# A change to a kernel

A Trainium2 kernel in raw Bass. Each change is traced through the code before it is run; then its result is given, and at the end why.

## The inputs

From the reference program:

~~~python
D_MODEL = 1024
BATCH = 1
SEQ = 512
DEPTH = 1
CHUNK = 64
N_META = 16
EPS = 1e-6
POOL_GROUPS = 4
POOL_WINDOWS = (2, 4, 8, 16)
POOL_WIDTH = D_MODEL // 4
POOL_GDIM = POOL_WIDTH // POOL_GROUPS
CONV_WIDTH = D_MODEL // 4
CONV_KSIZE = 31
FOX_HEADS = 8
FOX_HEAD_DIM = 64
FOX_WIDTH = FOX_HEADS * FOX_HEAD_DIM
Q_BLOCK = 128
N_BRANCH = 3
IN_SPLITS = (POOL_WIDTH, CONV_WIDTH, CONV_WIDTH, FOX_WIDTH, FOX_WIDTH, FOX_WIDTH, FOX_HEADS, N_BRANCH * D_MODEL)
N_IN = sum(IN_SPLITS)
N_GROUPS = 4
EXPERTS_PER_GROUP = 4
N_EXPERTS = N_GROUPS * EXPERTS_PER_GROUP
TOP_K = 2
EXPERT_HIDDEN = D_MODEL // 4
DEPTH_2 = 2
HEAD_DIM = 64
N_HEADS = D_MODEL // HEAD_DIM
A_KV_HEADS = 4
CMP_BLOCK = 32
CMP_STRIDE = 16
CMP_HIDDEN = 256
SEL_BLOCK = 64
N_SELECT = 16
WINDOW_A = 512
QUERY_BLOCK = 128
B_KV_HEADS = 2
WINDOW_B = 128
N_A_LAYERS = max(1, DEPTH_2 // 2)
D_FF = 2816
CONV_WIDTH_2 = 3
ROPE_THETA = 10000.0
NEG = -1e30
FORCE = 1e6
A_IN_COLS = sum(A_SPLIT)
def setup_inputs(seed=0):
    out = dict(first_inputs(seed))
    for name, value in second_inputs(seed + 1).items():
        if name != "x":
            out[name + "_2"] = value
    return out
def setup_inputs(seed=0):
    import zlib
    import numpy as np
    out = dict(_drawn_inputs(seed))
    spreads = {}
    factors = {'pool_b': 4.098,
     'conv_b': 4.715,
     'conv_ln_g': 3.561,
     'conv_ln_b': 4.772,
     'router_g_b': 3.297,
     'router_e_b': 8.0,
     'norm_attn_2': 7.506,
     'norm_ffn_2': 2.764,
     'kv_norm_2': 8.0,
     'b_sinks_2': 20.997,
     'ffn_conv_b_2': 2.81,
     'final_norm_2': 8.075}
    for name, (base, spread) in spreads.items():
        noise = np.random.default_rng([zlib.crc32(name.encode()), seed]).standard_normal(out[name].shape)
        drawn = base * np.exp(spread * noise) if base else spread * noise
        out[name] = jnp.asarray(drawn.astype(out[name].dtype))
    for name, factor in factors.items():
        out[name] = (out[name] * factor).astype(out[name].dtype)
    return out
~~~

## The kernel

This version passes the check below. Parts that the changes do not touch are left out, as marked.

~~~python
from contextlib import ExitStack
import numpy as np
import concourse.bass as bass
from concourse import mybir
F32 = mybir.dt.float32
F32R = mybir.dt.float32r
ALU = mybir.AluOpType
ACT = mybir.ActivationFunctionType
AX = mybir.AxisListType.X
P = 128
D = 1024
C = D // P
SEQ, META = 512, 16
T1, T2 = SEQ + META, SEQ
HALF = T1 // 2
QT = SEQ // P
HD = 64
EPS = 1e-6
NEG = -1e30
KC = 8
# ... lines 21 to 24 left out
N_EXP, EXP_HID = 16, 256
NH, A_G, B_G = 16, 4, 2
CMP_B, CMP_S, CMP_HID = 32, 16, 256
NC = SEQ // CMP_S - CMP_B // CMP_S + 1
WIN_B = 128
DFF = 2816
FC = DFF // P
SCALE = HD ** -0.5
# ... lines 33 to 39 left out
U = {}
N_UNITS = 0
for _name, _count in PARTS:
    U[_name] = N_UNITS
    N_UNITS += _count
SLOTS = 4
AHEAD = 3
# ... lines 47 to 55 left out
VECS = [("norm1", 8), ("norm2", 8), ("final1", 8), ("attn0", 8), ("ffn0", 8), ("kv", 8), ("attn1", 8), ("ffn1", 8),
        ("final2", 8), ("pool_b", 2), ("pool_s", 2), ("conv_b", 2), ("ln_g", 2), ("ln_b", 2), ("conv_w", 2 * KS),
        ("bforget", 1), ("fw0", 2 * FC * 4), ("fw1", 2 * FC * 4), ("sink", NH), ("rbias", N_GRP + N_EXP),
# ... lines 59 to 65 left out
CONSTS = [("ident", P), ("ones", P), ("rot", P), ("causal", P), ("band", 2 * P), ("poolw", 2 * P),
          ("cosq", SEQ), ("sinq", SEQ), ("cosc", NC), ("sinc", NC), ("cmask", QT * NC), ("w2k", 4 * P), ("w2v", 2 * HD),
          ("before", P)]
C0 = {}
N_CONST = 0
for _name, _count in CONSTS:
    C0[_name] = N_CONST
# ... lines 73 to 80 stand in the diff
for _name, _count in STAGES:
    R[_name] = N_RES
    N_RES += _count
PAIRS = 4
STAGED = [("ot1", 4), ("merge", 48), ("wo1", 8), ("cmp", 2), ("rope2", 24), ("wo2", 8), ("ffn0_in", 2 * FC),
          ("ffn0_out", 8), ("q3", 16), ("k3", 2), ("wo3", 8), ("ffn1_in", 2 * FC), ("ffn1_out", 8)]
E0 = {}
N_EV = 0
for _name, _count in STAGED:
    E0[_name] = N_EV
    N_EV += _count
EV_SLOTS = 4
# ... lines 93 to 113 left out
STEPS = [(_x, _kt) for _x, (_b, _half) in enumerate(BLOCKS) for _kt in range(QT if _b else 1)]
LAST = [max(_i for _i, (_y, _kt) in enumerate(STEPS) if _y == _x) for _x in range(len(BLOCKS))]
# ... lines 116 to 119 left out
def max_column(half, b):
    return (HD if half == 0 else 0) + (2 if b == 0 else b - 1)
def mask_column(half):
    return (HD if half == 0 else 0) + 32
# ... lines 124 to 130 stand in the diff
    L0[_name] = N_ALONE
    N_ALONE += _count
X0 = {"n1": 0, "n2": C, "na0": 2 * C, "nf0": 3 * C, "na1": 4 * C, "kv": 5 * C, "nf_1": 6 * C}
HID0 = {"pool": 0, "conv": 2, "merge": 4, "ffn0": 12, "ffn1": 12 + FC}
SQ0 = {"n1": 0, "ln": C, "n2": C + 2, "nf1": 2 * C + 2, "nf0": 3 * C + 2, "na1": 4 * C + 2, "nf_1": 5 * C + 2, "nfin": 6 * C + 2}
SUMS = {"n1": 2, "ln": 2, "n2": 2, "nf1": 2, "nf0": 2, "na1": 2, "nf_1": 2, "nfin": 2}
S0 = {_name: sum(list(SUMS.values())[:_i]) for _i, _name in enumerate(SUMS)}
ADD0 = {_name: _i * (C - 2) for _i, _name in enumerate(("n1", "n2", "nf0", "na1", "nf_1", "nfin"))}
# ... lines 139 to 145 left out
def splits(n, late=False):
    return n + 1 - (CMP_UNITS if late or isinstance(n, int) and n >= U["cmp"] + CMP_UNITS else 0)
def whole_unit(n):
    return U["cmp"] <= n < U["cmp"] + CMP_UNITS
def hidden_done(c):
    return M_HID if c == 0 else 6 * c + 2
def output_done(c):
    return M_UNITS if c == CELLS - 1 else 6 * c + 10
def hidden_result(c):
    return R["cells"] + (2 * c - 1 if c else 0)
# ... lines 156 to 161 stand in the diff
        def sb(name, shape, dt=F32):
            return ctx.enter_context(nc.sbuf_tensor(name, shape, dt))
        def sem(name):
            return ctx.enter_context(nc.semaphore(name))
        arena_at = (nc.sbuf_base + 31) // 32 * 32
        sb("arena", [P, 2 * FC * SEQ])
        HIDH = nc.alloc_sbuf_tensor_at("hid_hi", [P, FC * SEQ], F32R, offset=arena_at)
        HIDL = nc.alloc_sbuf_tensor_at("hid_lo", [P, FC * SEQ], F32R, offset=arena_at + FC * SEQ * 4)
# ... lines 170 to 179 left out
        EV = sb("staged", [P, EV_SLOTS, 2 + T1])
# ... lines 181 to 195 left out
        WALK = sb("cell_walk", [P, 2, CELLS + 1], mybir.dt.int32)
# ... lines 197 to 313 left out
        V3 = over("v3", [P, QT, P])
# ... lines 315 to 318 left out
        VFM = over("v_feature_major", [P, SEQ])
# ... lines 320 to 333 left out
        lin_free = sem("lin_free")
        ev_used = sem("ev_used")
        y_ready = sem("y_ready")
        hi_ready = sem("hi_ready")
        x_ready = sem("x_ready")
# ... lines 339 to 345 left out
        sq_used = sem("sq_used")
        act_asked = sem("act_asked")
        act_done = sem("act_done")
        dve_step = sem("dve_step")
# ... lines 350 to 355 stand in the diff
        mask_ready = sem("mask_ready")
        masked = sem("masked")
        sum_inverted = sem("sum_inverted")
        weigh_ready = sem("weigh_ready")
# ... lines 360 to 428 left out
        def pair(r):
            return PS[:, 2 * (r % PAIRS):2 * (r % PAIRS) + 2, :]
        def halves(ap):
            return ap.rearrange("p (a n) -> p a n", a=2)
        def staged(e, width, shift=2):
            return EV[:, e % EV_SLOTS, shift:shift + width]
# ... lines 435 to 503 left out
        def turning_order(count):
            order = [(0, False)]
# ... lines 506 to 530 left out
        def _(sp):
# ... lines 532 to 544 left out
            for m in range(M_HID):
                sp.wait_ge(unit_used, U["kc"] + m + 1 - SLOTS)
                sp.dma_start(moe_slot("raw", m), experts[m, :, :]).then_inc(m_loaded[m], 16)
            sp.wait_ge(walk_ready, 1)
            sp.wait_ge(lin_done, L0["xt"] + 2 * QT)
            for c in range(1, CELLS):
                before = sp.value_load(WALK[0:1, 1, c - 1:c], min_val=0, max_val=6 * (N_EXP - 1))
# ... lines 552 to 595 left out
        def _(pool):
# ... lines 597 to 603 left out
            pool.wait_ge(lin_done, L0["gath"] + C)
            for k in range(TILES):
                pool.memset(Y[:, k, :], 0.0).then_inc(y_zeroed, 1)
            pool.wait_ge(lin_done, L0["scat"] + C)
            pool.memset(VV[:, :, :, :, HD:2 * HD].rearrange("p b g t n -> p (b g t) n"), 1.0).then_inc(ones_set, 1)
            pool.memset(VC[:, :, HD:2 * HD], 1.0).then_inc(ones_set, 1)
            pool.wait_ge(unit_used, U["wo2"])
# ... lines 611 to 616 left out
        def _(pe):
# ... lines 618 to 632 left out
            def unit(n, slot, r, rslot, t, src, ready=None, chunks=range(KC), first=True, last=True, ends=True, late=False, marks=True):
                pe.wait_ge(split_ready, splits(n, late))
                if first:
                    take_pair(r)
                chunks = list(chunks)
                for j, k in enumerate(chunks):
                    if ready is not None:
                        pe.wait_ge(ready[0], ready[1] + (j + 1) * (ready[2] if len(ready) > 2 else 1))
                    hi, lo = src(j)
                    mm = three(out_of(rslot, t), slot, k, moving_of(hi, lo, t), first and j == 0, last and j == len(chunks) - 1)
                if marks:
                    mm.then_inc(unit_used if ends else lin_done, 1)
            def two_units(n, r, t, src, ready):
# ... lines 646 to 648 left out
                for k in range(KC):
                    pe.wait_ge(ready[0], ready[1] + k + 1)
# ... lines 651 to 655 left out
            def x_of(t):
                return lambda k: (XH[:, k, T1 - t:T1], XL[:, k, T1 - t:T1])
            def turn(r, source, t):
                take_pair(r)
                tiles = token_tiles1() if t == T1 else [(P * i, 0, P * i, P) for i in range(QT)]
                for first, bank, col, rows in tiles:
                    mm = pe.transpose(pair(r)[0:rows, bank, col:col + P], source[:, first:first + rows], ident)
                mm.then_inc(lin_done, 1)
            def token_units(n0, r0, count, t, src, spare0, scaled0=None):
                for x, (c, turned_) in enumerate(turning_order(count)):
                    r = r0 + x
                    if turned_:
                        if scaled0 is None:
                            pe.wait_ge(lin_free, r0 + turning_order(count).index((c, False)) + 1)
                        else:
                            pe.wait_ge(scaled, scaled0 + c + 1)
                        turn(r, spare(spare0 + c, t), t)
                    else:
                        unit(n0 + c, (n0 + c) % SLOTS, r, r % PAIRS, t, src)
            def norm_sum(stage, r, t, chunks=C):
                take_pair(r)
                for c in range(chunks):
                    s = SQ0[stage] + c
                    pe.wait_ge(sq_ready, s + 1)
                    for o, a in ((0, 0), (1, HALF)) if t == T1 else ((0, 0),):
                        w = HALF if t == T1 else T2
                        mm = pe.matmul(pair(r)[:, o, 0:w], const("ones"), SQ[:, s % 2, a:a + w],
                                       start=c == 0, stop=c == chunks - 1, skip_group_check=True)
                    mm.then_inc(sq_used, 1)
# ... lines 685 to 706 stand in the diff
                def step(i, n):
                    if exists(kind, i, n):
                        a = number(kind, i, n)
                        q = queries(kind, n)
                        k, keys = keys_of(kind, i, n)
                        if n % (body // 2) == 0:
                            pe.wait_ge(q_staged, at(i, 2, 2 * Q0[kind] + 1 + n // (body // 2)))
# ... lines 714 to 744 left out
                    if exists(kind, i, n - lag - 1) and not (meta and exists(kind, i, n - lag)):
# ... lines 746 to 750 left out
                        def output(c, m, j, first, last):
                            _, width, src, tile = key_tiles(kind, m)[j]
# ... lines 753 to 779 left out
            def residual(name, t, src, ready):
                n0, r0 = U[name], R[name]
                for c in range(C):
                    unit(n0 + c, (n0 + c) % SLOTS, r0 + c, (r0 + c) % PAIRS, t, src, None if c else ready)
            def gathered_sum(stage, t):
                take_pair(R[stage])
                for x in range(2):
                    if x == 0:
                        pe.wait_ge(sq_added, ADD0[stage] + C - 2)
                    else:
                        pe.wait_ge(sq_ready, SQ0[stage] + C)
                    for o, a in ((0, 0), (1, HALF)) if t == T1 else ((0, 0),):
                        w = HALF if t == T1 else T2
                        mm = pe.matmul(pair(R[stage])[:, o, 0:w], const("ones"), SQ[:, x, a:a + w],
                                       start=x == 0, stop=x == 1, skip_group_check=True)
                    mm.then_inc(sq_used, 1)
# ... lines 796 to 798 left out
            def ffn(layer, norm):
                n0, r0 = U[f"ffn{layer}_in"], R[f"ffn{layer}_in"]
# ... lines 801 to 807 left out
                n0, r0 = U[f"ffn{layer}_out"], R[f"ffn{layer}_out"]
                with pe.Fori(0, 2) as i:
                    for j in range(4):
                        for part in range(3):
                            m = 3 * j + part
                            pe.wait_ge(hid_ready, HID0[f"ffn{layer}"] + min(FC, (part + 1) * KC))
# ... lines 814 to 847 left out
            with pe.Fori(0, 4) as i:
                for m in range(2):
# ... lines 850 to 853 left out
                    pe.wait_ge(ev_used, E0["merge"])
# ... lines 855 to 965 left out
            for o, sums in enumerate((SQ[:, 0, 0:T2], TS[:, 2, 0:T2])):
                pe.matmul(pair(R["nf1"])[:, o, 0:T2], const("ones"), sums, start=True, stop=True).then_inc(sq_used, 1)
# ... lines 968 to 1075 left out
            def spread_share(p, b):
# ... lines 1077 to 1081 left out
                elif b == 1:
# ... lines 1083 to 1087 left out
                for part, share in enumerate((SHAREH, SHAREL)):
                    mm = pe.matmul(spread_bank(b), CHOOSE[:, b, :], share[:, :], start=part == 0, stop=part == 1)
                mm.then_inc(spread_done, 1)
            def first_maxima(c):
                if c == 6:
                    pe.wait_ge(cmp_keys_hi, 1)
                    find_cmp_max(0)
                if c == 7:
# ... lines 1096 to 1102 stand in the diff
            pe.wait_ge(forms_ready, 1)
            for p in range(PAIRS2):
                for i in range(N_STEPS):
                    scores_turned(p, i)
# ... lines 1107 to 1117 left out
                    elif p:
# ... lines 1119 to 1121 left out
            def late_chunks(c, first, last):
                n, r = U["wo2"] + c, R["wo2"] + c
                if r % PAIRS >= 2:
                    pe.wait_ge(o_kept, PAIRS2 * N_BLOCKS)
                unit(n, n % SLOTS, r, r % PAIRS, T2, lambda k: (o_hi(first + k, T2), o_lo(first + k, T2)), (oa_ready, first), range(first, last),
                     first=first == 0, last=last == C, ends=last == C, marks=last == C)
# ... lines 1128 to 1132 left out
            for c in range(AHEAD):
                late_chunks(c, C - 1, C)
            for c in range(AHEAD, C):
                n, r = U["wo2"] + c, R["wo2"] + c
# ... lines 1137 to 1151 stand in the diff
            residual("wo3", T2, lambda k: (o_hi(k, T2), o_lo(k, T2)), (o_ready, O0["swa"], 2 * QT))
            ffn(1, "nf_1")
            gathered_sum("nfin", T2)
        @block.scalar
        def _(act):
# ... lines 1157 to 1162 left out
            def high_weights(n, i=None, per=0):
                if i is None and n >= N_UNITS:
                    return
                if i is None and n >= U["kc"] and moe_ahead[0]:
                    moe_high(n - U["kc"])
                    return
                if i is None and whole_unit(n):
                    return
                slot, loads = n % SLOTS, 16 * (n // SLOTS + 1)
                act.wait_ge(raw_loaded[slot], loads if i is None else i * (16 * per // SLOTS) + loads)
                act.activation(w_hi[:, slot, :], raw[:, slot, :], ACT.Copy).then_inc(hi_split, 1)
            def by_unit(n):
                act.wait_ge(unit_used, n + 1)
            def alone(l):
                act.wait_ge(lin_done, l + 1)
# ... lines 1178 to 1183 left out
            def stage(rslot, e, eslot, t, func=ACT.Copy, back=EV_SLOTS - 1, **more):
                if not isinstance(e, int) or e - back > 0:
                    act.wait_ge(ev_used, e - back)
                evacuate(rslot, EV[:, eslot, 2:2 + t], t, func, **more)
            def squares(stage_, src, ready, count=C):
                for c in range(count):
                    s = SQ0[stage_] + c
                    if ready is not None:
                        act.wait_ge(ready[0], ready[1] + c + 1)
                    if s >= 2:
                        act.wait_ge(sq_used, S0[stage_] + c - 1)
# ... lines 1195 to 1200 left out
            def root(stage_, r, t, width):
                act.wait_ge(sq_used, S0[stage_] + SUMS[stage_])
# ... lines 1203 to 1273 left out
            def turned_outputs(stage_, count, t):
                for c in range(count):
                    r, e = R[stage_] + c, E0[stage_] + c
                    alone(L0[stage_] + c)
                    if e >= EV_SLOTS:
                        act.wait_ge(ev_used, e - (EV_SLOTS - 1))
                    if t == T1:
                        act.activation(staged(e, META), pair(r)[:, 1, 0:META], ACT.Copy)
                    act.activation(staged(e, T2, 2 + t - T2), pair(r)[:, 0, :], ACT.Copy).then_inc(lin_free, 1)
            def residual(name, t, norm, units=1, scaled=False, early=0):
                root_table()
                for c in range(C):
# ... lines 1286 to 1288 left out
                    by_unit(last)
                    stage((R[name] + c) % PAIRS, E0[name] + c, (E0[name] + c) % EV_SLOTS, t)
                    if c < C - early:
                        high_weights(last + AHEAD + early)
                    act.wait_ge(ev_used, E0[name] + c + 1)
# ... lines 1294 to 1296 left out
                    if scaled:
                        act.wait_ge(y_ready, X0[norm] + c + 1)
                        act.activation(XH[:, c, T1 - t:T1], TS[:, c % 2, 0:t], ACT.Copy).then_inc(hi_ready, 1)
            def ffn(layer):
                e0 = E0[f"ffn{layer}_in"]
                with act.Fori(0, FC // 2) as i:
                    for j in range(2):
                        high_weights(U[f"ffn{layer}_in"] + 2 * j + AHEAD, i, 4)
                        act.wait_ge(ev_used, e0 + i * 4 + 2 * j + 1)
# ... lines 1306 to 1328 stand in the diff
            for c in range(C):
                act.wait_ge(x_loaded[c // 2], 16)
                if c > 3:
                    act.wait_ge(sq_added, ADD0["n1"] + c - 3)
                act.activation(first_squares(c), H[:, c, :], ACT.Square).then_inc(sq_ready, 1)
            for n in range(2):
                high_weights(n)
            root("n1", R["n1"], T1, D)
            high_parts(X0["n1"], T1, x_hi(T1))
            for n in range(2, SLOTS):
                high_weights(n)
            r, n = R["in1"], U["pool"]
            for c in range(6):
                by_unit(n + c)
                if c < 2:
                    evacuate((r + c) % PAIRS, apad[:, c, 16:16 + T1], T1)
                elif c < 4:
# ... lines 1346 to 1355 left out
            act.activation(staged(1, T1)[0:FOX_H, :], staged(0, T1)[0:FOX_H, :], ACT.Abs).then_inc(act_step, 1)
            act.wait_ge(act_step, 1)
            act.activation(staged(3, T1)[0:FOX_H, :], staged(1, T1)[0:FOX_H, :], ACT.Exp, scale=-1.0).then_inc(act_step, 1)
# ... lines 1359 to 1389 left out
            for part in range(2):
                act.dma_start(NF[part:part + 1, :, :].bitcast(F32), staged(part, T1)[0:FOX_H, :]).then_inc(rows_moved, 16)
# ... lines 1392 to 1495 left out
            for c in range(C):
# ... lines 1497 to 1500 left out
                act.wait_ge(y_ready, X0["na0"] + c + 1)
                act.activation(XH[:, c, META:T1], TS[:, c % 2, 0:T2], ACT.Copy).then_inc(hi_ready, 1)
            for c in range(4):
                r = R["kc"] + c if c < 2 else R["vc"] + c - 2
                if c == 2:
                    act.wait_ge(sq_used, S0["nf1"] + 2)
                    act.activation(TS[:, 2, 0:T2], pair(R["nf1"])[:, 0, :], ACT.Sqrt, bias=vec("eps"), scale=1.0 / D).then_inc(act_done, 1)
# ... lines 1508 to 1539 left out
            act.wait_ge(ev_used, E0["cmp"])
            act.activation(staged(E0["cmp"], 2 * NC), pair(r + 2)[:, 0, 0:2 * NC], ACT.Copy).then_inc(lin_free, 1)
# ... lines 1542 to 1544 left out
            act.activation(staged(E0["cmp"] + 1, 2 * NC), pair(r + 5)[:, 0, 0:2 * NC], ACT.Copy).then_inc(lin_free, 1)
# ... lines 1546 to 1557 left out
            def queries_high(n):
                act.wait_ge(rope_ready, ROPE0["rope2"] + 4 + n + 1)
                if n >= 2:
                    act.wait_ge(unit_used, U["wo2"])
                    act.wait_ge(rope_ready, ROPE0["rope2"] + 12)
# ... lines 1563 to 1566 left out
            def max_queries_high(n, half):
                if n:
                    act.wait_ge(unit_used, U["wo2"])
# ... lines 1570 to 1572 left out
            def max_to_rows(n, half):
                act.wait_ge(max_turned, n + 1)
                act.activation(QM[n][half][other_rows(half), :], PS[other_rows(half), 7, :], ACT.Copy, scale=-1.0).then_inc(max_rows, 1)
            def cmp_keys_or_more(c):
                if c == 0:
                    act.wait_ge(rope_ready, ROPE0["rope2"])
                    keys_high(lambda rows, half: KC1[rows, half, :, :], lambda rows: KCMP[rows, :, :]).then_inc(cmp_keys_hi, 1)
                if 1 <= c <= 4:
                    b, gp = divmod(c - 1, 2)
                    act.wait_ge(rope_ready, ROPE0["rope2"] + c)
# ... lines 1583 to 1601 left out
            def keep_outputs(p, x):
# ... lines 1603 to 1605 left out
                if p == 0 and x == 0:
                    act.wait_ge(rope_ready, ROPE0["q3"])
# ... lines 1608 to 1627 left out
            for p in range(PAIRS2):
# ... lines 1629 to 1646 left out
                else:
                    high_weights(U["wo2"] + AHEAD)
# ... lines 1649 to 1651 left out
            residual("wo2", T2, "nf0", scaled=True, early=1)
            root("nf0", R["nf0"], T2, D)
            ffn(0)
            root("na1", R["na1"], T2, D)
            def kv_high(c):
                for x in kv_chunks(c):
                    act.wait_ge(y_ready, X0["kv"] + x + 1)
                    act.activation(o_hi(x, T2), TS[:, x % 2, 0:T2], ACT.Copy).then_inc(hi_ready, 1)
            exp_table()
# ... lines 1661 to 1676 stand in the diff
            ffn(1)
            root("nfin", R["nfin"], T2, D)
        @block.vector
        def _(dve):
# ... lines 1681 to 1687 left out
            def low_weights(n, i=None, per=0):
                if i is None and n >= N_UNITS:
                    return
                if i is None and n >= U["kc"] and moe_ahead[0]:
                    moe_low(n - U["kc"])
# ... lines 1693 to 1696 left out
                dve.wait_ge(hi_split, splits(n) if i is None else i * per + splits(n))
# ... lines 1698 to 1709 left out
            def normed(gain, count0, t, hi, lo, used):
                if used:
                    dve.wait_ge(unit_used, used)
                for c in range(C + 1):
                    if c < C:
                        if count0 + c >= 2:
                            dve.wait_ge(x_ready, count0 + c - 1)
                        dve.scalar_tensor_tensor(out=TS[:, c % 2, 0:t], in0=H[:, c, T1 - t:T1], scalar=vec(gain, c), in1=TS[:, 2, 0:t],
                                                 op0=ALU.mult, op1=ALU.mult).then_inc(y_ready, 1)
                    if c:
                        dve.wait_ge(hi_ready, count0 + c)
                        dve.tensor_tensor(lo(c - 1), TS[:, (c - 1) % 2, 0:t], hi(c - 1).bitcast(F32), ALU.subtract).then_inc(x_ready, 1)
# ... lines 1722 to 1729 left out
            def residual(name, t, norm, gain=None, units=1, early=0):
# ... lines 1731 to 1737 left out
                for c in range(C):
# ... lines 1739 to 1743 left out
                    dve.tensor_tensor(h, h, staged(E0[name] + c, t), ALU.add).then_inc(ev_used, 1)
                    if c >= 2:
                        add_squares(c - 1)
                    if gain:
                        x = X0[norm] + c
                        dve.wait_ge(ev_used, E0[name] + c + 1)
                        dve.wait_ge(x_ready, x - 1)
                        dve.tensor_scalar(TS[:, c % 2, 0:t], h, vec(gain, c), None, ALU.mult).then_inc(y_ready, 1)
                        dve.wait_ge(hi_ready, x + 1)
                        dve.tensor_tensor(XL[:, c, T1 - t:T1], TS[:, c % 2, 0:t], XH[:, c, T1 - t:T1].bitcast(F32),
                                          ALU.subtract).then_inc(x_ready, 1)
                    if c < C - early:
                        low_weights(last + AHEAD + early)
            def attention(kind):
                body, lag = len(ITEMS[kind]), LAG[kind]
                late = lag + (2 if kind == "fox" else 3)
                def step(i, n):
                    if exists(kind, i, n - late):
# ... lines 1762 to 1770 left out
                        else:
                            rows, col = out_place(kind, c, m)
                            dve.wait_ge(o_hi_ready, at(c, len(ITEMS[kind]), m + 1))
# ... lines 1774 to 1816 left out
            def feature_parts(stage_, count, t, first):
                for c in range(count):
                    dve.wait_ge(lin_free, R[stage_] + c + 1)
                    parts(staged(E0[stage_] + c, t), o_hi(first + c, t), o_lo(first + c, t)).then_inc(ev_used, 1)
            def rotated(stage_, n0, count, dest, cos, sin, between=None):
# ... lines 1822 to 1834 stand in the diff
                    if between:
                        between(c)
            def ffn(layer):
                n0, r0, e0 = U[f"ffn{layer}_in"], R[f"ffn{layer}_in"], E0[f"ffn{layer}_in"]
                w0 = V0[f"fw{layer}"]
                before, per = steps[0], 2 * 6
                dve.wait_ge(pads_zeroed, 8)
                with dve.Fori(0, FC // 2) as i:
                    steps[0] = i * per + before
                    for j in range(2):
                        for m in (2 * j, 2 * j + 1):
                            slot = (e0 + m) % EV_SLOTS
                            w = [vecs[:, bass.ds(i * 16 + (w0 + 4 * m + q), 1)] for q in range(4)]
                            y = SQ[:, j, 0:T2] if m == 2 * j else TS[:, j, 0:T2]
                            dve.wait_ge(unit_used, n0 + i * 4 + m + 1)
                            dve.wait_ge(ev_used, e0 + i * 4 + m - 3)
                            dve.tensor_tensor(EV[:, slot, 2:2 + T2], PS[:, 2 * ((r0 + m) % PAIRS), :], TS[:, 2, 0:T2], ALU.mult)\
                               .then_inc(lin_free, 1)
                            dve.wait_ge(lin_free, r0 + i * 4 + m + 1)
                            then(dve.tensor_scalar(y, EV[:, slot, 2:2 + T2], w[2], w[3], ALU.mult, ALU.add))
                            then(dve.scalar_tensor_tensor(out=y, in0=EV[:, slot, 1:1 + T2], scalar=w[1], in1=y, op0=ALU.mult, op1=ALU.add))
                            dve.scalar_tensor_tensor(out=y, in0=EV[:, slot, 0:T2], scalar=w[0], in1=y, op0=ALU.mult, op1=ALU.add)\
                               .then_inc(ev_used, 1)
                            low_weights(n0 + m + AHEAD, i, 4)
                        dve.wait_ge(act_done, DONE0[f"ffn{layer}"] + i * 2 + j + 1)
                        dve.wait_ge(ev_used, e0 + i * 4 + 2 * j + 2)
# ... lines 1861 to 1946 left out
            with dve.Fori(0, 4) as i:
                for m in range(2):
# ... lines 1949 to 1952 left out
                    for g in range(3):
                        dve.wait_ge(lin_free, r + i * 12 + 4 + g)
                        dve.tensor_tensor(TS[:, g, 0:T2], staged(e + g, T2), staged(e + 3 + g, T2), ALU.mult).then_inc(ev_used, 1)
                    dve.wait_ge(ev_used, e + i * 12 + 3)
                    dve.tensor_tensor(TS[:, 0, 0:T2], TS[:, 0, 0:T2], TS[:, 1, 0:T2], ALU.add).then_inc(ev_used, 1)
                    dve.wait_ge(ev_used, e + i * 12 + 4)
                    dve.tensor_tensor(TS[:, 0, 0:T2], TS[:, 0, 0:T2], TS[:, 2, 0:T2], ALU.add).then_inc(ev_used, 1)
                    dve.wait_ge(ev_used, e + i * 12 + 5)
                    hi = HIDH[:, bass.ds(i * (2 * T1) + (C + m) * T1, T2)]
                    lo = HIDL[:, bass.ds(i * (2 * T1) + (low - (C - m) * T1), T2)]
                    dve.tensor_copy(hi, TS[:, 0, 0:T2]).then_inc(ev_used, 1)
                    dve.wait_ge(ev_used, e + i * 12 + 6)
# ... lines 1965 to 2032 left out
            dve.wait_ge(lin_done, L0["rank"] + 1)
# ... lines 2034 to 2088 left out
            dve.wait_ge(lin_done, L0["slots"] + 1)
# ... lines 2090 to 2167 left out
            def next_input(c):
# ... lines 2169 to 2172 left out
                dve.wait_ge(x_ready, x - 1)
# ... lines 2174 to 2176 left out
                dve.tensor_tensor(XL[:, c, META:T1], TS[:, c % 2, 0:T2], XH[:, c, META:T1].bitcast(F32), ALU.subtract).then_inc(x_ready, 1)
            def add_both(c):
                dve.wait_ge(sq_ready, SQ0["nf1"] + c + 1)
# ... lines 2180 to 2187 left out
            for c in range(C):
                dve.wait_ge(lin_done, L0["scat"] + c + 1)
# ... lines 2190 to 2194 left out
            dve.wait_ge(act_done, DONE0["nf1"] + 1)
            root1, both = TS[:, 2, 0:T2], SQ[:, 0, 0:T2]
            then(dve.reciprocal(root1, root1))
            dve.wait_ge(x_ready, X0["na0"] + C)
            dve.scalar_tensor_tensor(out=TS[:, 0, 0:T2], in0=pair(R["nf1"])[:, 1, :], scalar=1.0 / D, in1=root1, op0=ALU.mult, op1=ALU.mult)\
               .then_inc(lin_free, 1)
            dve.wait_ge(lin_free, R["nf1"] + 1)
            dve.tensor_tensor(TS[:, 0, 0:T2], TS[:, 0, 0:T2], root1, ALU.mult).then_inc(act_asked, 1)
            low_weights(U["kc"] + AHEAD)
            dve.wait_ge(act_done, DONE0["nf1"] + 2)
            then(dve.reciprocal(TS[:, 0, 0:T2], TS[:, 0, 0:T2]))
            then(dve.tensor_tensor(both, TS[:, 0, 0:T2], root1, ALU.mult))
            for c in range(4):
                dve.wait_ge(lin_free, R["kc"] + c + 1 if c < 2 else R["vc"] + c - 1)
# ... lines 2209 to 2229 left out
            then(dve.tensor_tensor(COSR2[:, :], const("cosq"), both, ALU.mult))
            then(dve.tensor_tensor(SINR2[:, :], const("sinq"), both, ALU.mult))
# ... lines 2232 to 2265 left out
            dve.wait_ge(lin_free, R["cmp"] + 6)
            k_, kr = (staged(E0["cmp"] + x, 2 * NC).rearrange("p (g n) -> p g n", g=2) for x in range(2))
            cosc, sinc = (const(x).unsqueeze(1).to_broadcast([P, 2, NC]) for x in ("cosc", "sinc"))
            ta, tb = (TS[:, x, 0:2 * NC].rearrange("p (g n) -> p g n", g=2) for x in range(2))
            dve.tensor_tensor(ta, k_, cosc, ALU.mult).then_inc(ev_used, 1)
            dve.tensor_tensor(tb, kr, sinc, ALU.mult).then_inc(ev_used, 1)
            dve.wait_ge(ev_used, E0["cmp"] + 2)
            dve.tensor_tensor(KCMP[:, :, 0:NC], ta, tb, ALU.add).then_inc(rope_ready, 1)
            def keys_low(lo, source, hi):
                for half in range(2):
                    rows = head_rows(half)
                    last = dve.tensor_tensor(lo(rows, half), source(rows), hi(rows, half).bitcast(F32), ALU.subtract)
# ... lines 2278 to 2371 left out
            reciprocal_root(R["na1"], T2)
            dve.tensor_tensor(COSR[:, :], const("cosq"), TS[:, 2, 0:T2], ALU.mult).then_inc(mask_ready, 1)
            dve.tensor_tensor(SINR[:, :], const("sinq"), TS[:, 2, 0:T2], ALU.mult).then_inc(mask_ready, 1)
# ... lines 2375 to 2378 left out
            dve.wait_ge(unit_used, U["q3"])
            def kv_input(c):
                for x in kv_chunks(c):
                    dve.wait_ge(rope_ready, ROPE0["q3"] + c + 1)
                    dve.wait_ge(x_ready, X0["kv"] + x)
                    dve.tensor_scalar(TS[:, x % 2, 0:T2], H[:, x, META:T1], vec("kv", x), None, ALU.mult).then_inc(y_ready, 1)
                    dve.wait_ge(hi_ready, X0["kv"] + x + 1)
                    dve.tensor_tensor(o_lo(x, T2), TS[:, x % 2, 0:T2], o_hi(x, T2).bitcast(F32), ALU.subtract).then_inc(x_ready, 1)
            rotated("q3", U["q3"], 8, lambda c: Q3[:, c, :], COSR[:, :], SINR[:, :], kv_input)
# ... lines 2388 to 2398 stand in the diff
            attention("swa")
            residual("wo3", T2, "nf_1", "ffn1")
            reciprocal_root(R["nf_1"], T2)
            ffn(1)
# ... lines 2403 to 2412 left out
def lay_stream(a):
# ... lines 2414 to 2419 left out
    seq.append(np.concatenate([gate, branch[None]], axis=0).transpose(1, 0, 2, 3).reshape(-1, P, UNIT))
# ... lines 2421 to 2423 left out
    q, kc, vc, ks, vs, kw, vw, gl = np.split(w, np.cumsum([NH * HD] + [A_G * HD] * 6), axis=1)
    q = q.reshape(D, 2, 2, 4, HD).transpose(0, 1, 3, 2, 4).reshape(D, D)
    gates = np.zeros((D, P), np.float32)
    for pair in range(PAIRS2):
        for half in range(2):
# ... lines 2429 to 2453 left out
    return np.ascontiguousarray(np.concatenate([hid, w2.reshape(N_EXP, M_OUT, P, UNIT)], axis=1).reshape(-1, P, UNIT))
def lay_vecs(a):
# ... lines 2456 to 2473 left out
    for pair in range(PAIRS2):
        for half in range(2):
            gated[sum_row(pair, half, 0)] = 0.0
    out["cgate"] = gated
    for layer in range(2):
        w = np.concatenate([np.asarray(a["ffn_conv_w_2"])[layer], np.asarray(a["ffn_conv_b_2"])[layer][None]], axis=0)
        out[f"fw{layer}"] = w.reshape(4, 2, FC, P).transpose(3, 2, 1, 0).reshape(P, -1)
    return np.ascontiguousarray(np.concatenate([out[n].astype(np.float32) for n, _ in VECS], axis=1))
def lay_consts(a):
    f = np.float32
    rot = np.zeros((P, P), f)
    half = HD // 2
    for h in range(2):
        for d in range(half):
            rot[h * HD + d + half, h * HD + d] = -1.0
            rot[h * HD + d, h * HD + d + half] = 1.0
    i, j = np.arange(P)[:, None], np.arange(P)[None, :]
    causal = np.where(j <= i, 0.0, NEG)
    band = np.concatenate([np.where(j > i, 0.0, NEG), causal], axis=1)
    ends = np.arange(NC) * CMP_S + CMP_B - 1
    seen = np.maximum(np.arange(SEQ), ends[0])[:, None]
    cmask = np.where(ends[None, :] <= seen, 0.0, NEG).reshape(QT, P, NC).transpose(1, 0, 2).reshape(P, -1)
    angle = f(10000.0) ** (-np.arange(half, dtype=f) / f(half))
# ... lines 2497 to 2502 stand in the diff
        lo = HD * (g % 2)
        poolw[lo:lo + HD, (g // 2) * P + lo:(g // 2) * P + lo + HD] = pw[g]
    w2 = np.asarray(a["a_cmp_w2_2"])[0].reshape(2, 2, P, HD)
    w2k = np.zeros((P, 2, 2, P), f)
    for j in range(2):
        w2k[:, j, 0, 0:HD] = w2[0, j]
# ... lines 2509 to 2515 stand in the diff
def lay_inverse_counts():
    out = np.zeros((P, 2, T1), np.float32)
    for g, window in enumerate((2, 4, 8, 16)):
        lo = HD * (g % 2)
        out[lo:lo + HD, g // 2, :] = 1.0 / np.minimum(np.arange(T1) + 1, window)
    return out
def kernel(**inputs):
# ... lines 2523 to 2525 left out
    arrays = {"stream": lay_stream(inputs), "experts": lay_experts(inputs), "x_fm": np.ascontiguousarray(h.T.reshape(C, P, T1).transpose(1, 0, 2)),
              "vecs_in": lay_vecs(inputs), "consts_in": lay_consts(inputs), "inv_counts": lay_inverse_counts(),
              "iota": np.tile(np.arange(PAIRED, dtype=np.float32), (P, 1))}
# ... lines 2529 to 2534 left out
~~~

## The check

Each version is built for the chip and then run in the instruction-level simulator with its race detector on. The run must end, and the outputs must be finite and agree with the reference within bounds. A version can fail by a data race, a semaphore race, a deadlock, NaN or inf, wrong values, a read of memory that it has not written, or a refusal by the build. The simulator fills memory that was never written with NaN and refuses most reads of bytes that still belong to an earlier tile.

## Change 1, to the kernel above

~~~diff
--- before.py
+++ after.py
@@ -73,8 +73,8 @@
     N_CONST += _count
 STAGES = [("n1", 1), ("in1", 11), ("pool", 2), ("v1", 8), ("ln", 1), ("k1a", 1), ("lnv", 1), ("k1b", 3), ("ot1", 4), ("merge", 48), ("wo1", 8),
           ("n2", 1), ("router", 1), ("routerT", 1), ("xt", 2 * QT), ("rank", 1), ("gath", C), ("slots", 1), ("cells", 2 * CELLS), ("scat", C),
-          ("kc", 2), ("nf1", 1), ("vc", 2), ("gl", 1), ("tok2", 8), ("cmp", 7), ("rope2", 24), ("wo2", 8),
-          ("nf0", 1), ("ffn0_in", 2 * FC), ("ffn0_out", 8), ("na1", 1), ("q3", 16), ("kv3", 4), ("wo3", 8),
+          ("kc", 2), ("nf1", 1), ("vc", 2), ("gl", 1), ("tok2", 8), ("cmp", 7), ("rope2", 12), ("wo2", 8),
+          ("nf0", 1), ("ffn0_in", 2 * FC), ("ffn0_out", 8), ("na1", 1), ("q3", 8), ("kv3", 3), ("wo3", 8),
           ("nf_1", 1), ("ffn1_in", 2 * FC), ("ffn1_out", 8), ("nfin", 1)]
 R = {}
 N_RES = 0
@@ -124,7 +124,7 @@
 def at(i, stride, base=0):
     return i * stride + base
 ALONE = [("pool", 2), ("v1", 4), ("ln", 1), ("ot1", 4), ("merge", 16), ("routerT", 1), ("xt", 2 * QT), ("rank", 1), ("gath", C), ("slots", 1), ("scat", C), ("tok2", 4), ("cmp", 5),
-         ("rope2", 12), ("q3", 8), ("k3", 1), ("v3", 1)]
+         ("v3", 1)]
 L0 = {}
 N_ALONE = 0
 for _name, _count in ALONE:
@@ -156,6 +156,7 @@
 def output_result(c):
     return R["cells"] + (2 * c + 2 if c < CELLS - 1 else 2 * CELLS - 1)
 ROPE0 = {"rope2": 1, "q3": 13, "k3": 21}
+TURN0 = {"rope2": 0, "q3": 12, "k3": 20}
 DONE0 = {"fg": 0, "ln": 1, "router": 3, "nf1": 4, "ffn0": 6, "ffn1": 6 + FC}
 def build(nc, stream, experts, x_in, vecs_in, consts_in, invcnt_in, iota_in, out):
     with ExitStack() as ctx:
@@ -350,6 +351,7 @@
         act_step = sem("act_step")
         dve_ready = sem("dve_ready")
         rope_ready = sem("rope_ready")
+        halves_moved = [sem(f"halves_moved{x}") for x in range(2)]
         q_staged = sem("q_staged")
         zeros_written = sem("zeros_written")
         rows_moved = sem("rows_moved")
@@ -685,22 +687,15 @@
             def rotate(e, r, width=T2):
                 take_pair(r)
                 pe.matmul(pair(r)[:, 0, 0:width], const("rot"), staged(e, width), start=True, stop=True).then_inc(lin_done, 1)
-            def rope_chunks(n0, r0, e0, count, src, ready=None, summed=None, between=None):
-                for c in range(count + 1):
-                    if ready is not None and c < 2:
-                        if c == 0:
-                            unit(n0, n0 % SLOTS, r0, r0 % PAIRS, T2, src, ready)
-                            gathered_sum(summed, T2)
-                            unit(n0 + 1, (n0 + 1) % SLOTS, r0 + 1, (r0 + 1) % PAIRS, T2, src)
-                    elif c < count:
-                        r = r0 + 2 * c - (1 if c else 0)
-                        unit(n0 + c, (n0 + c) % SLOTS, r, r % PAIRS, T2, src)
-                    if c:
-                        before = 2 * (c - 1) - (1 if c > 1 else 0)
-                        pe.wait_ge(lin_free, r0 + before + 1)
-                        rotate(e0 + before, r0 + 2 * c if c < count else r0 + 2 * count - 1)
-                        if between:
-                            between(c - 1)
+            def rope_chunks(n0, r0, count, src, ready=None, summed=None, between=None):
+                for c in range(count):
+                    unit(n0 + c, (n0 + c) % SLOTS, r0 + c, (r0 + c) % PAIRS, T2, src, None if c else ready)
+                    if summed is not None and c == 0:
+                        gathered_sum(summed, T2)
+                    if between and c:
+                        between(c - 1)
+                if between:
+                    between(count - 1)
             def attention(kind, results):
                 body, depth, lag = len(ITEMS[kind]), DEPTH[kind], LAG[kind]
                 fox = kind == "fox"
@@ -1096,7 +1091,7 @@
                     pe.wait_ge(keys_ready, 4)
                 for x in range(4 * (c - 7), 4 * (c - 6)) if 7 <= c < 11 else ():
                     find_max(0, x)
-            rope_chunks(U["ks"], R["rope2"], E0["rope2"], 12, x_of(T2), between=first_maxima)
+            rope_chunks(U["ks"], R["rope2"], 12, x_of(T2), between=first_maxima)
             turn_max(0)
             pe.wait_ge(lin_free, R["wo2"])
             pe.wait_ge(ones_set, 2)
@@ -1137,15 +1132,13 @@
                 pe.wait_ge(o_kept, PAIRS2 * N_BLOCKS)
                 unit(n, n % SLOTS, r, r % PAIRS, T2, lambda k: (o_hi(k, T2), o_lo(k, T2)))
             ffn(0, "nf0")
-            rope_chunks(U["q3"], R["q3"], E0["q3"], 8, x_of(T2), (x_ready, X0["na1"]), "na1")
+            rope_chunks(U["q3"], R["q3"], 8, x_of(T2), (x_ready, X0["na1"]), "na1")
             r = R["kv3"]
             pe.wait_ge(x_ready, X0["kv"] + C)
             for x, n in enumerate((U["k3"], U["v3"])):
                 unit(n, n % SLOTS, r + x, (r + x) % PAIRS, T2, lambda k: (o_hi(k, T2), o_lo(k, T2)))
-            pe.wait_ge(lin_free, r + 1)
-            rotate(E0["k3"], r + 2)
             pe.wait_ge(scaled, 12)
-            turn(r + 3, VFM[:, :], T2)
+            turn(r + 2, VFM[:, :], T2)
             pe.wait_ge(rope_ready, ROPE0["k3"] + 1)
             pe.wait_ge(mask_ready, 4)
             attention("swa", R["wo3"])
@@ -1306,23 +1299,24 @@
                         act.activation(SQ[:, j, 0:T2], SQ[:, j, 0:T2], ACT.Silu).then_inc(act_done, 1)
                         high_weights(U[f"ffn{layer}_in"] + 2 * j + 1 + AHEAD, i, 4)
                 residual(f"ffn{layer}_out", T2, ("na1", "nfin")[layer], 3, scaled=layer == 0)
+            def swap_halves(e, turn, ready):
+                act.wait_ge(lin_free, ready)
+                act.wait_ge(ev_used, e - 2)
+                for x in range(4):
+                    to, of = 32 * x, 32 * (x ^ 1)
+                    act.dma_start(staged(e + 1, T2)[to:to + 32, :], staged(e, T2)[of:of + 32, :]).then_inc(halves_moved[turn % 2], 16)
             def rope_results(name, n0, count, scale_from, between=None):
                 r0, e0 = R[name], E0[name]
-                order = [(0, False)]
-                for c in range(1, count):
-                    order += [(c, False), (c - 1, True)]
-                order.append((count - 1, True))
-                for n, (c, turned_) in enumerate(order):
-                    if turned_:
-                        alone(L0[name] + c)
-                        stage((r0 + n) % PAIRS, e0 + n, (e0 + n) % EV_SLOTS, T2, back=3 if c < count - 1 else 2)
-                        if between:
-                            between(c)
-                    else:
-                        by_unit(n0 + c)
-                        stage((r0 + n) % PAIRS, e0 + n, (e0 + n) % EV_SLOTS, T2, back=1 if n else 0,
-                              scale=SCALE if c >= scale_from else 1.0)
-                        high_weights(n0 + c + AHEAD)
+                for c in range(count):
+                    e = e0 + 2 * c
+                    by_unit(n0 + c)
+                    stage((r0 + c) % PAIRS, e, e % EV_SLOTS, T2, back=2, scale=SCALE if c >= scale_from else 1.0)
+                    high_weights(n0 + c + AHEAD)
+                    swap_halves(e, TURN0[name] + c, r0 + c + 1)
+                    if between and c:
+                        between(c - 1)
+                if between:
+                    between(count - 1)
             act.wait_ge(vecs_loaded, 16)
             act.wait_ge(pads_zeroed, 7)
             root_table()
@@ -1661,16 +1655,15 @@
             rope_results("q3", U["q3"], 8, 0, kv_high)
             r, e = R["kv3"], E0["k3"]
             by_unit(U["k3"])
-            stage(r % PAIRS, e, e % EV_SLOTS, T2, back=0)
+            stage(r % PAIRS, e, e % EV_SLOTS, T2, back=2)
             high_weights(U["k3"] + AHEAD)
-            alone(L0["k3"])
-            stage((r + 2) % PAIRS, e + 1, (e + 1) % EV_SLOTS, T2, back=1)
+            swap_halves(e, TURN0["k3"], r + 1)
             high_weights(U["v3"] + AHEAD)
             act.wait_ge(zeros_written, 5)
             act.wait_ge(rope_ready, ROPE0["q3"] + 8)
             stage_queries("swa", 0, 0)
             alone(L0["v3"])
-            act.activation(V3[:, :, :], pair(r + 3)[:, 0, :].rearrange("p (i n) -> p i n", i=QT), ACT.Copy).then_inc(lin_free, 2)
+            act.activation(V3[:, :, :], pair(r + 2)[:, 0, :].rearrange("p (i n) -> p i n", i=QT), ACT.Copy).then_inc(lin_free, 2)
             attention("swa")
             residual("wo3", T2, "nf_1", scaled=True)
             root("nf_1", R["nf_1"], T2, D)
@@ -1822,13 +1815,13 @@
                 r0, e0 = R[stage_], E0[stage_]
                 for c in range(count):
                     low_weights(n0 + c + AHEAD)
-                    at = 2 * c - (1 if c else 0)
-                    rot = 2 * c + 2 if c < count - 1 else 2 * count - 1
-                    dve.wait_ge(lin_free, r0 + rot + 1)
+                    at, rot, turn = 2 * c, 2 * c + 1, TURN0[stage_] + c
+                    dve.wait_ge(lin_free, r0 + c + 1)
                     dve.wait_ge(rope_ready, ROPE0[stage_] + c)
                     if stage_ == "q3" and c:
                         dve.wait_ge(x_ready, X0["kv"] + KV_CHUNKS[c])
                     dve.tensor_tensor(TS[:, 0, 0:T2], staged(e0 + at, T2), cos, ALU.mult).then_inc(ev_used, 1)
+                    dve.wait_ge(halves_moved[turn % 2], 64 * (turn // 2 + 1))
                     dve.tensor_tensor(TS[:, 1, 0:T2], staged(e0 + rot, T2), sin, ALU.mult).then_inc(ev_used, 1)
                     dve.wait_ge(ev_used, e0 + 2 * c + 2)
                     dve.tensor_tensor(dest(c), TS[:, 0, 0:T2], TS[:, 1, 0:T2], ALU.add).then_inc(rope_ready, 1)
@@ -2388,11 +2381,11 @@
             low_weights(U["k3"] + AHEAD)
             dve.wait_ge(unit_used, U["v3"] + 1)
             dve.tensor_tensor(VFM[:, :], pair(R["kv3"] + 1)[:, 0, :], TS[:, 2, 0:T2], ALU.mult).then_inc(scaled, 1)
-            dve.wait_ge(lin_free, R["kv3"] + 2)
             low_weights(U["v3"] + AHEAD)
             dve.wait_ge(rope_ready, ROPE0["k3"])
-            e = E0["k3"]
+            e, turn = E0["k3"], TURN0["k3"]
             dve.tensor_tensor(TS[:, 0, 0:T2], staged(e, T2), COSR[:, :], ALU.mult).then_inc(ev_used, 1)
+            dve.wait_ge(halves_moved[turn % 2], 64 * (turn // 2 + 1))
             dve.tensor_tensor(TS[:, 1, 0:T2], staged(e + 1, T2), SINR[:, :], ALU.mult).then_inc(ev_used, 1)
             dve.wait_ge(ev_used, e + 2)
             dve.tensor_tensor(K3[:, :], TS[:, 0, 0:T2], TS[:, 1, 0:T2], ALU.add).then_inc(rope_ready, 1)
@@ -2497,6 +2490,7 @@
     def table(fn, pos):
         t = fn((pos.astype(f)[:, None] * angle[None, :]).astype(f)).T
         return np.concatenate([t] * 4, axis=0)
+    signed = np.where(np.arange(P)[:, None] % HD < half, f(-1.0), f(1.0))
     pw = np.asarray(a["pool_w"])[0]
     poolw = np.zeros((P, 2 * P), f)
     for g in range(4):
@@ -2509,7 +2503,7 @@
         w2k[:, j, 1, HD:P] = w2[0, j]
     pos = np.arange(SEQ)
     out = {"ident": np.eye(P), "ones": np.ones((P, P)), "rot": rot, "causal": causal, "band": band, "poolw": poolw,
-           "cosq": table(np.cos, pos), "sinq": table(np.sin, pos), "cosc": table(np.cos, ends), "sinc": table(np.sin, ends),
+           "cosq": table(np.cos, pos), "sinq": signed * table(np.sin, pos), "cosc": table(np.cos, ends), "sinc": table(np.sin, ends),
            "cmask": cmask, "w2k": w2k.reshape(P, -1), "w2v": w2[1].transpose(1, 0, 2).reshape(P, -1),
            "before": np.triu(np.ones((P, P)), 1)}
     return np.ascontiguousarray(np.concatenate([out[n].astype(f) for n, _ in CONSTS], axis=1))
~~~

### Trace

1. Hunks in order.
- STAGES: rope2 24 to 12, q3 16 to 8, kv3 4 to 3. This moves R[...], the lin_free targets and the PSUM pairs.
- ALONE: rope2, q3 and k3 leave the lin_done numbering.
- TURN0 is new: 0, 12, 20.
- halves_moved is new: two semaphores.
- PE rope_chunks: no rotation matmul, so one result per chunk.
- PE callers: the k3 rotate and its lin_free wait go, and V turns in r + 2.
- ACT: swap_halves issues four DMAs inside EV; rope_results stages one result per chunk with back=2.
- ACT k3/v3: back=2, a swap, and pair(r + 2).
- DVE rotated and k3: new lin_free targets and a wait on halves_moved; one lin_free wait is removed.
- Constants: sinq gets a sign.

2. Arithmetic. The matmul gives out[m] = sum of rot[k, m] * x[k], so out[d] = -x[d+32] and out[d+32] = x[d] for d < 32. The copies run x = 0..3 with `of = 32 * (x ^ 1)`: 0 from 32, 32 from 0, 64 from 96, 96 from 64. `signed` is -1 where p % 64 < 32. The product matches in both halves of both heads. COSR2/SINR2 and COSR/SINR come from cosq and sinq. The compressed keys keep sinc unsigned and keep a rotation matmul. The scale is applied while staging, before the copy. Values agree.

3. EV numbering. STAGED gives cmp 60, rope2 62..85, wo2 86, ffn0_in 94, ffn0_out 138, q3 146..161, k3 162, 163, wo3 164. Chunk 0 of rope2: e = 62 is slot 2, the swap goes to slot 3, and both wait for ev_used 60. Their former numbers 58 and 59 are used at 59 and 60. Chunk 1: e = 64, slots 0 and 1, wait 62, which covers cmp 60 and 61. Chunk 6: e = 74, wait 72, former numbers 70 and 71. Chunk 11: e = 84, wait 82, former 80 and 81. q3 chunk 0: wait 144, slots 2 and 3, former 142 and 143. k3: wait 160, former 158 and 159. Following wo2 (86, default back 3) waits 83 and reuses slot 2 of number 82. All counts are enough. Any extra use of EV between wo1 and rope2 would lie in left-out lines.

4. Can a copy's source be rewritten while the DMA reads it? Slot e is restaged as e + 4 after ev_used reaches e + 2. That is DVE's second multiply, which sits behind `dve.wait_ge(halves_moved[turn % 2], 64 * (turn // 2 + 1))`. All four DMAs have ended by then.

5. Is the copy issued before the staging write lands? `act.wait_ge(lin_free, ready)` with r0 + c + 1 requires this chunk's own increment, since only r0 + c results come before it. For q3 the preceding result na1 is freed before staging: root precedes rope_results on ACT, and in the k3 case q3's eight are ACT's own. The DMA therefore sees finished data.

6. Can two turns' increments mix on one semaphore? Four DMAs give 64. Turns 0, 2, 4 target 64, 128, 192 on semaphore 0; turn 11 targets 384 on semaphore 1; turn 12 targets 448; turn 20 targets 704. Swap c waits for ev_used e0 + 2c - 2, hence for the second multiply of chunk c - 2, which already met its full target. For turn 20, ev_used 160 is the second multiply of q3 chunk 6, turn 18. The Trainium skill's DMA page warns that an intermediate count names no landed bytes when two transfers share a semaphore; here only the full multiple is waited on, and the next same-parity group starts after it.

7. DVE k3 lost `dve.wait_ge(lin_free, R["kv3"] + 2)`. Who orders staged(e) before its first read? `low_weights(U["v3"] + AHEAD)` waits on hi_split. ACT's matching `high_weights(U["v3"] + AHEAD)` stands after swap_halves, which itself waited for lin_free r + 1. The order is indirect but complete. The second operand has the 704 wait.

8. lin_free totals: rope2 has 12 stages for 12 results, q3 eight for eight. kv3: k3 gives 1 and the V3 copy gives 2, total 3. VFM was read before `scaled` 12, and turn(r + 2) waits for that. lin_done: the removed entries total 21 and so do the removed rotates (12 + 8 + 1); `alone(L0["v3"])` stays the increment after cmp.

9. Deadlock? ACT stages c after DVE chunk c - 2, then runs between(c - 1). DVE's kv_input(c - 1) needs kv_high(c - 1), which comes after stage c and swap c, neither of which needs DVE chunk c - 1. low_weights(n0 + c + 3) in DVE chunk c needs ACT's high_weights after stage c, which precedes the swap. PE runs unit c, then between(c - 1), in the old order. In the first trips unit 1 needs only its weights and an older pair. No cycle appears.

10. PE lost the wait `pe.wait_ge(lin_free, r0 + before + 1)` ahead of first_maxima. It ordered PE after ACT staging, not after rope_ready; the printed maxima wait on cmp_keys_hi and keys_ready themselves. T2 units still write only index 0 of each pair, as the rotates did. The banks of the maxima are in left-out lines.

11. PSUM phase. rope2 moves R by 12 and q3 by 8 more, so wo2 through q3 keep their pair modulo 4. kv3 moves wo3 and later by 21, so their pairs step back by one. ffn loops and residual index by R % PAIRS on all engines, and the four-result loops still close. Does wo3's first unit meet a bank that attention output still occupies? Its own first `o_ready` wait covers the first chunk only. The output banks of swa are left out, so no collision can be shown; this is the main doubt.

12. Legality: the DMAs are fp32 SBUF to SBUF from ACT, 32 partitions taken from dim 0, 512 contiguous elements, no cast. Columns 0:2 of each EV slot stay untouched, so the ffn pads survive.

13. Forecast. No printed line leads to a fault. The riskiest new access is the DMA into slot e + 1, closed by `act.wait_ge(ev_used, e - 2)` and the halves_moved wait. The remaining risk is the shifted wo3 pair against attention banks. A pass is expected.

Verdict before the run: it passes the check (chance of passing: 77 in 100).

### Result

The version passed the check. It also gave the right result on a Trainium2 chip.

## Why change 1 passed

A near version failed with a data race:

~~~text
RaceCondition: Single-core race (core 0)
WRITE(staged) without proper synchronization with prior op READ(staged) that updates halves_moved0 to 16, but this WRITE only waited on halves_moved0 >= 0. The prior op is SDMA packets on HWDGE queue of Activation (qActDynamicHW) engines 0,1,2,3,4,5,6,7,8,9,10,11,12,13,14,15 (#7 on engine 0).
Prior Instruction I-11351 : ACT DMACopy wait:S[ev_used]>=60 out=[dt.float32@staged_set+1592:[[2120, 32], [1, 512]]] in=[dt.float32@staged_set+68902:[[2120, 32], [1, 512]]] queue=qActDynamicHW mode=Copy oob_is_err=True cce_op=AluOpType.bypass single_packet=False ant_dge_precooked=False  update:S[halves_moved0]+=16
[cut]
~~~

From that version to this one:

~~~diff
--- before.py
+++ after.py
@@ -1311,5 +1311,5 @@
                     e = e0 + 2 * c
                     by_unit(n0 + c)
-                    stage((r0 + c) % PAIRS, e, e % EV_SLOTS, T2, scale=SCALE if c >= scale_from else 1.0)
+                    stage((r0 + c) % PAIRS, e, e % EV_SLOTS, T2, back=2, scale=SCALE if c >= scale_from else 1.0)
                     high_weights(n0 + c + AHEAD)
                     swap_halves(e, TURN0[name] + c, r0 + c + 1)
@@ -1656,5 +1656,5 @@
             r, e = R["kv3"], E0["k3"]
             by_unit(U["k3"])
-            stage(r % PAIRS, e, e % EV_SLOTS, T2)
+            stage(r % PAIRS, e, e % EV_SLOTS, T2, back=2)
             high_weights(U["k3"] + AHEAD)
             swap_halves(e, TURN0["k3"], r + 1)
~~~

The easiest place to break is the source slot of the half swap. `swap_halves` starts four DMAs that read slot `e`. DVE's first multiply then raises `ev_used` to e + 1 without any wait on `halves_moved`. Only the second multiply stands behind `dve.wait_ge(halves_moved[turn % 2], 64 * (turn // 2 + 1))`, so only e + 2 shows that the copies have ended. In the rope loops and for k3, `back=2` makes the staging of e + 4 wait for exactly e + 2.

The near version used the default `back=EV_SLOTS - 1`, which is 3, and so waited only for e + 1. Its message fits chunk 0 of rope2. The copy waits for `ev_used` 60. Its output offset 1592 is 3 * 530 + 2, slot 3. Its input 68902 is 32 * 2120 + 1062, slot 2 from partition 32. The message does not name the WRITE; it is likely the staging of number 66 into slot 2, which waited for 63 there and waits for 64 here.

The rule comes from the message and the code. The DMA page of the Trainium skill agrees: only the full completion count shows that a DMA is finished. Here that is 64 for four copies. The sign in `sinq` and the `32 * (x ^ 1)` pairing reproduce the rotation.

The trace in hindsight. The forecast was right. Step 4 decided it: the second multiply sits behind the full `halves_moved` count.

Step 4's "restaged as e + 4 after ev_used reaches e + 2" is false at the ends: wo2 numbers 86 and 88 wait for 83 and 85, and wo3's 164 and 166 for 161 and 163, each e + 1. Step 3's "All counts are enough" fails there too: 83 is the unguarded first multiply. Other waits close these cases: `act.wait_ge(rope_ready, ROPE0["q3"])`, which needs 13, and `ROPE0["q3"] + 8`, which needs 21; for 166, `act.wait_ge(ev_used, E0[name] + c + 1)` in the residual has already waited for 165.

Step 8's "VFM was read before `scaled` 12" is false: DVE writes VFM there and reads `pair(R["kv3"] + 1)`.

Steps 10 and 11 left banks in omitted lines; the simulator and chip passes showed no fault from them.

To carry over. When a DMA is added that reads a rotating slot, check that the count guarding the slot's reuse comes from an instruction that waited for that DMA's full completion, not merely from another reader of the slot; check the stages that follow the loop as well.
